# A change to a kernel

A Trainium2 kernel in raw Bass. Each change is traced through the code before it is run; then its result is given, and at the end why.

## The inputs

From the reference program:

~~~python
D_MODEL = 1024
BATCH = 1
SEQ = 128
DEPTH = 2
DEC_BATCH = 1
DEC_SEQ = 128
PAST_LEN = 128
GRID_W = 64
N_EVEN = (DEPTH + 1) // 2
N_ODD = DEPTH // 2
EPS = 1e-6
SSD_HEADS = 16
SSD_HEAD_DIM = 64
D_SSD = SSD_HEADS * SSD_HEAD_DIM
SSD_GROUPS = 2
SSD_STATE = 128
SSD_CONV = 5
SSD_CHUNK = 128
CONV_DIM = D_SSD + 2 * SSD_GROUPS * SSD_STATE
ATT_HEADS = 16
ATT_KV_HEADS = 4
ATT_REP = ATT_HEADS // ATT_KV_HEADS
ATT_HEAD_DIM = 64
D_ATT = ATT_HEADS * ATT_HEAD_DIM
ATT_KV_DIM = ATT_KV_HEADS * ATT_HEAD_DIM
WINDOW = 128
ATT_BLOCK = 128
ATT_SCALE = ATT_HEAD_DIM ** -0.5
ROPE_BASE = 10000.0
GLA_HEADS = 4
GLA_DK = D_MODEL // 2
GLA_DV = D_MODEL
GLA_HEAD_K = GLA_DK // GLA_HEADS
GLA_HEAD_V = GLA_DV // GLA_HEADS
GLA_LOWRANK = 16
GLA_GATE_NORM = 16.0
GLA_CHUNK = 64
N_EXPERT_GROUPS = 4
EXPERTS_PER_GROUP = 4
N_EXPERTS = N_EXPERT_GROUPS * EXPERTS_PER_GROUP
TOP_K = 2
D_EXPERT = 512
D_IN_EVEN = D_SSD + CONV_DIM + 2 * SSD_HEADS + D_ATT + 2 * ATT_KV_DIM
~~~

The reference program's inputs, by name, type and shape:

~~~text
x_prompt: float32 [1, 128, 1024]
x_sample: float32 [1, 128, 1024]
cache_k_attn: float32 [1, 1, 128, 4, 64]
cache_v_attn: float32 [1, 1, 128, 4, 64]
state_ssd_fwd: float32 [1, 1, 16, 64, 128]
state_ssd_bwd: float32 [1, 1, 16, 64, 128]
state_gla_fwd: float32 [1, 1, 4, 128, 256]
state_gla_bwd: float32 [1, 1, 4, 128, 256]
c: float32 [1, 1024]
c_ctx: float32 [1024]
w_ada: float32 [2, 1024, 6144]
b_ada: float32 [2, 6144]
norm_mix_w: float32 [2, 1024]
norm_ffn_w: float32 [2, 1024]
w_in_even: float32 [1, 1024, 4128]
conv_w: float32 [1, 5, 1536]
conv_b: float32 [1, 1536]
dt_bias_fwd: float32 [1, 16]
dt_bias_bwd: float32 [1, 16]
a_log_fwd: float32 [1, 16]
a_log_bwd: float32 [1, 16]
d_skip: float32 [1, 16]
ssd_norm_w: float32 [1, 1024]
attn_sink: float32 [1, 16]
w_out_even: float32 [1, 2048, 1024]
w_in_odd: float32 [1, 1024, 3104]
w_gk2_fwd: float32 [1, 16, 512]
b_gk_fwd: float32 [1, 512]
w_gk2_bwd: float32 [1, 16, 512]
b_gk_bwd: float32 [1, 512]
gla_norm_w: float32 [1, 256]
w_out_odd: float32 [1, 1024, 1024]
w_router_group: float32 [2, 1024, 4]
b_router_group: float32 [2, 4]
w_router_expert: float32 [2, 1024, 16]
b_router_expert: float32 [2, 16]
w_gate_exp: float32 [2, 16, 1024, 512]
w_up_exp: float32 [2, 16, 1024, 512]
w_down_exp: float32 [2, 16, 512, 1024]
final_norm_w: float32 [1024]
~~~

## The kernel

This version passes the check below. Parts that the changes do not touch are left out, as marked.

~~~python
from contextlib import ExitStack
import numpy as np
import concourse.bass as bass
from concourse import mybir
F32 = mybir.dt.float32
ACT = mybir.ActivationFunctionType
ALU = mybir.AluOpType
AX = mybir.AxisListType
P = 128
D = 1024
KT = D // P
T = 256
NS = 2
GRID_W = 64
EPS = 1e-6
HEADS, HP, NST = 16, 64, 128
CONV_TILES = 12
TAPS = 5
KVH = 4
SCALE = 0.125
LOWRANK = 16
GH, GK, GV, CH = 4, 128, 256, 64
GLA_SCALE = float(GK) ** -0.5
NE, FE = 16, 512
FT = FE // P
CHUNK = 2048
RING = 6
PER_EXPERT = 6
PAIRS = NE // 2
CAP = 64
PAIR_ORDER = [(a, c) for a in range(2) for c in range(4)] + [(a, c) for a in range(2) for c in (4, 5)]
assert 2 * PER_EXPERT % RING == 0 and RING >= PER_EXPERT
COMBOS = ((0, 0, 0), (0, 0, 1), (0, 1, 1), (0, 1, 0), (1, 0, 0), (1, 1, 1))
BADA, NMIX, NFFN = 0, 96, 112
CONVW, CONVB, SSDN, GLAN, FINN, CVEC, CCTX = 128, 188, 200, 208, 210, 218, 226
(IDENT, ONES, MEAN_D, MEAN_V, LE, GE, GT, LT, BLE, BGE, BGT, BLT, COS, SIN, ROT, IOTA) = range(16)
NCONST = 17
ADA = 384
FAR = 1024.0
# ... lines 40 to 64 left out
DTX, DTA, DTT, DTE, DTU, DTL, DT, TE, WS = 0, 64, 128, 192, 256, 320, 384, 448, 480
CBM = 512
MX, NEGM, RSUM, SNKD, SNKE, RINV = 0, 16, 32, 48, 64, 80
(LG, GMAX, OHG, GEX, EPR, EL, EMX, OH1, P2, M2, OH2, DEN, GPR, LOC, CMB, VAL, VMX, SEL, RK, CNT) = \
    (0, 40, 48, 56, 64, 96, 104, 120, 128, 136, 144, 152, 156, 160, 192, 224, 232, 256, 288, 320)
def build(nc, A, O):
    with ExitStack() as ctx:
        def sb(name, shape):
            return ctx.enter_context(nc.sbuf_tensor(name, shape, F32))
        sems = {}
        def S(name):
            if name not in sems:
                sems[name] = ctx.enter_context(nc.semaphore(name))
            return sems[name]
        ring = sb("ring", [P, RING, CHUNK])
        cst = sb("cst", [P, NCONST, P])
# ... lines 81 to 85 left out
        mods = sb("mods", [P, 2, 48, NS])
# ... lines 87 to 109 left out
        need = ctx.enter_context(nc.sbuf_tensor("need", [P, 2], mybir.dt.int32))
        pref = sb("pref", [P, 4])
        eps = sb("eps", [P, 1])
        ps = ctx.enter_context(nc.psum_tensor("ps", [P, 8, 512], F32))
        zero = rows[:, :, :].rearrange("p a b -> p (a b)")
        def C(n):
            return cst[:, n, :]
        def W(i):
            return wide[:, i, :]
# ... lines 119 to 122 left out
        U = xpf[:, 0:2048]
        KTC, KTL, KTP = xpf[:, 0:512], xpf[:, 512:1024], xpf[:, 1024:1536]
        QR, KR = xpf[:, 1536:2560], xpf[:, 2560:3072]
        ATT = xpf[:, 0:1024].rearrange("p (s h t) -> p s h t", s=NS, h=GH)
        ATB = xpf[:, 1024:2048].rearrange("p (s h t) -> p s h t", s=NS, h=GH)
        CT = W(0).rearrange("p (i t) -> p i t", i=PAIRS)
        DISP, DISW = W(2), W(3)
        HG = W(1)[:, 0:1024].rearrange("p (k c) -> p k c", k=KT)
        YS = W(1)[:, 1024:2048]
        HACT = W(4)[:, 0:512].rearrange("p (a f c) -> p a f c", a=2, f=FT)
        SIL = W(4)[:, 512:1024].rearrange("p (a f c) -> p a f c", a=2, f=FT)
        YT = W(5)[:, 0:1024].rearrange("p (m a c) -> p m a c", m=KT, a=2)
        O_HG = W(4)[:, 1024:1536].rearrange("p (k c) -> p k c", k=KT)
        O_ACT, O_SIL = (W(4)[:, c:c + 256].rearrange("p (f c) -> p f c", f=FT) for c in (1536, 1792))
        O_YT = W(5)[:, 1024:1536].rearrange("p (m c) -> p m c", m=KT)
        O_CT = W(5)[0:CAP, 1536:1792]
        O_DISP, O_DISW = W(5)[:, 1792:1920], W(5)[:, 1920:2048]
        O_YS = W(1)[0:CAP, 0:1024]
        def tk(s):
            return slice(s * P, (s + 1) * P)
        def heads(ap, n=HEADS):
            return ap.rearrange("p (h w) -> p h w", h=n)
        w_in = (A["w_in_even"][0], A["w_in_odd"][0])
        w_out = (A["w_out_even"][0], A["w_out_odd"][0])
        IN = ([1024 + 256 * i for i in range(6)] + [3616, 3872] + [2592 + 256 * i for i in range(4)]
              + [256 * i for i in range(4)],
              [256 * i for i in range(12)])
        n_ada = 6 * D // 256
        n_first = 2 * D // 256
        n_out = (w_out[0].shape[0] // 256, w_out[1].shape[0] // 256)
        per_pair = n_ada // PAIRS
        a_slots = ((W(0), W(1), W(3)), tuple(x[:, :, :].rearrange("p k t -> p (k t)") for x in (zs, yatt, qT)))
        a_sums = (W(4).rearrange("p (c g n) -> p c g n", c=4, g=NS), xbf[:, 0:3 * 512].rearrange("p (c g n) -> p c g n", c=3, g=NS))
        def dve_tiles(n):
            return 5 if n < n_first else 6 if n < n_ada else KT
        def summed(n, rounds=0):
            return rounds * (per_pair * KT * NS) + NS * sum(dve_tiles(x) for x in range(n + 1))
        pos, at = {}, 0
        for name, n in (("in0", len(IN[0])), ("out0", n_out[0]), ("moe0", NE * PER_EXPERT), ("in1", len(IN[1])), ("out1", n_out[1]), ("moe1", NE * PER_EXPERT)):
            pos[name] = at
            at += n
        def slot(n, k):
            return ring[:, n % RING, :].rearrange("p (k n) -> p k n", k=k)
        def wait_landed(pe, n, rounds=0):
            pe.wait_ge(S(f"landed{n % RING}"), rounds * 16 + 16 * (n // RING + 1))
        def stepper(eng, name):
            count = [0]
            def step(ins):
                count[0] += 1
                ins.then_inc(S(name), 1)
                eng.wait_ge(S(name), count[0])
            return step
        def place(i, n):
            return (i % 2) * (n // 2) + i // 2
        def mm(pe, out, lhsT, rhs, first, last, shared=False):
            return pe.matmul(out, lhsT, rhs, start=first, stop=last, skip_group_check=shared)
        block = ctx.enter_context(nc.Block())
        @block.sync
        def _(sp):
            def load(n, src, k, rounds=0):
                sp.dma_start(slot(n, k), src).then_inc(S(f"landed{n % RING}"), 16)
            def wait_free(n, rounds=0):
                sp.wait_ge(S("slot_used"), rounds * RING + (n + 1 - RING))
            def ada(l, c):
                if l == 0:
                    n, rounds = c, 0
                else:
                    n, (rounds, c) = n_ada + c[1], (c[0], c[0] * per_pair + c[1])
                if l or n >= 3:
                    sp.wait_ge(S("mac_summed"), rounds * per_pair + (n - 2))
                src = A["w_ada"][l].rearrange("(k p) n -> p k n", p=P)[:, :, bass.ds(c * 256, 256)]
                sp.dma_start(a_slots[l][n % 3].rearrange("p (k n) -> p k n", k=KT), src).then_inc(S(f"ada_landed{n % 3}"), 16)
            def w_in_load(l, j):
                n = pos[f"in{l}"] + j
                if n >= RING:
                    wait_free(n)
                load(n, w_in[l][:, IN[l][j]:IN[l][j] + 256].rearrange("(k p) n -> p k n", p=P), KT)
# ... lines 200 to 205 left out
            for l in range(2):
# ... lines 207 to 214 left out
                wd = A["w_down_exp"][l].rearrange("e (j k p) d -> p e j k d", p=P, k=2)
                def expert(e, c, n):
                    if c < 4:
                        src = wgu[c // 2][:, bass.ds(e, 1), :, (c % 2) * 256:(c % 2 + 1) * 256]
                        return slot(n, KT), src.rearrange("p a k f -> p (a k) f")
                    src = wd[:, bass.ds(e, 1), c - 4, :, :]
                    return slot(n, 2), src.rearrange("p a k d -> p (a k) d")
                if l == 0:
                    sp.wait_ge(S("slot_used"), pos["out0"] + n_out[0])
                with sp.Fori(0, PAIRS) as i:
                    for n, (a, c) in enumerate(PAIR_ORDER):
                        if l == 0 and n in (2, 4, 6):
                            ada(1, (i, n // 2 - 1))
                        wait_free(base + n, i * (2 * PER_EXPERT // RING))
                        dst, src = expert(i * 2 + a, c, base + n)
                        sp.dma_start(dst, src).then_inc(S(f"landed{(base + n) % RING}"), 16)
                sp.wait_ge(S("need"), l + 1)
                most = sp.value_load(need[0:1, l:l + 1], min_val=0, max_val=T)
                with sp.If(most > CAP):
                    sp.wait_ge(S("slot_used"), base + NE * PER_EXPERT)
                    with sp.Fori(0, NE) as e:
                        with sp.Fori(1, T // CAP) as r:
                            it = e * (T // CAP - 1) + r
                            for c in range(PER_EXPERT):
                                sp.wait_ge(S(f"o{l}_used"), it * PER_EXPERT + (c + 1 - PER_EXPERT))
                                dst, src = expert(e, c, c)
                                sp.dma_start(dst, src).then_inc(S(f"o{l}_landed{c}"), 16)
                    sp.wait_ge(S(f"o{l}_used"), (NE * (T // CAP - 1) + 1) * PER_EXPERT)
            for s in range(NS):
                sp.wait_ge(S("y_tok"), 2 * s + 2)
                sp.dma_start(O[s][0], xtok[:, s, :]).then_inc(S("y_stored"), 16)
            sp.wait_ge(S("y_stored"), 32)
        O_STEPS = 6
        SMALL = 16 * (7 + 8 + 2 + 1 + 4)
        @block.gpsimd
        def _(pool):
            def load(dst, src):
                pool.dma_start(dst, src).then_inc(S("small_in"), 16)
            def spread(src, n):
                return src.rearrange("(a n) -> a n", a=1).broadcast_to([P, n])
# ... lines 255 to 291 left out
        def _(pe):
            def used(ins):
                ins.then_inc(S("slot_used"), 1)
            def turn(out, in_, n=P):
                return pe.transpose(out, in_, cst[0:n, IDENT, 0:n])
# ... lines 297 to 305 left out
            def ada(bank, col, sums, n, rounds=0):
                direct = range(dve_tiles(n), KT)
                if direct:
                    w = a_slots[0][n % 3].rearrange("p (k n) -> p k n", k=KT)
                    pe.wait_ge(S(f"ada_landed{n % 3}"), 16 * (n // 3 + 1))
                for m in range(2):
                    for k in direct:
                        mm(pe, ps[:, bank, col + 2 * m:col + 2 * m + 2], w[:, k, m * P:(m + 1) * P], csilu[:, k, :], k == direct[0], False, shared=True)
                    if m == 0:
                        pe.wait_ge(S("mac"), summed(n, rounds))
                    for g in range(NS):
                        last = mm(pe, ps[:, bank, col + 2 * m + g:col + 2 * m + g + 1], sums[:, g, m * P:(m + 1) * P], cst[:, ONES, 0:1], not direct, True, shared=True)
                last.then_inc(S("mac_summed"), 1)
            def ada0(n):
                ada(0, ADA + 4 * n, a_sums[0][:, n % 4], n)
            def norm(i):
                pe.wait_ge(S("sq"), i + 1)
                if i == 0:
                    pe.wait_ge(S("mods"), 1)
                for k in range(KT):
                    last = mm(pe, ps[:, 0, 0:T], C(MEAN_D), hT[:, k, :], k == 0, k == KT - 1)
                last.then_inc(S("ss"), 1)
            def project(n, b, by_token):
                wait_landed(pe, n)
                for m in range(2):
                    for k in range(KT):
                        if by_token:
                            last = mm(pe, ps[:, b, m * T:(m + 1) * T], hT[:, k, tk(m)], slot(n, KT)[:, k, :], k == 0, k == KT - 1)
                        else:
                            last = mm(pe, ps[:, b, m * T:(m + 1) * T], slot(n, KT)[:, k, m * P:(m + 1) * P], hT[:, k, :], k == 0, k == KT - 1)
                used(last)
# ... lines 337 to 349 left out
            def out_project(l, src):
                for c in range(n_out[l]):
                    n = pos[f"out{l}"] + c
                    wait_landed(pe, n)
                    for k in range(2):
                        t = 2 * c + k
                        for m in range(KT):
                            last = mm(pe, ps[:, 4 + m // 2, (m % 2) * T:(m % 2 + 1) * T], slot(n, 2)[:, k, m * P:(m + 1) * P],
                                      src(t), t == 0 and m % 2 == 0, t == 2 * n_out[l] - 1, shared=True)
                    used(last)
# ... lines 360 to 551 left out
            def moe(l):
# ... lines 553 to 578 left out
                    last.then_inc(S("ct_raw"), 1)
                pe.wait_ge(S("ct"), 4 * l + 4)
                base = pos[f"moe{l}"]
                def gate_up(bank, x, n0, wait, mark, cap=CAP):
                    for c in range(4):
                        wait(n0 + c)
                        for m in range(2):
                            o = (c // 2) * FT * cap + (2 * (c % 2) + m) * cap
                            for k in range(KT):
                                last = mm(pe, ps[:, bank, o:o + cap], slot(n0 + c, KT)[:, k, m * P:(m + 1) * P], x[:, k, :], k == 0, k == KT - 1)
                        mark(last)
                def down(bank, x, n0, wait, mark, cap=CAP):
                    wait(n0)
                    wait(n0 + 1)
                    for m in range(KT):
                        for f in range(FT):
                            last = mm(pe, ps[:, bank, m * cap:(m + 1) * cap], slot(n0 + f // 2, 2)[:, f % 2, m * P:(m + 1) * P], x[:, f, :], f == 0, f == FT - 1)
                            if m == KT - 1 and f % 2:
                                mark(last)
                def gather(i):
                    for k in range(KT):
                        for s in range(NS):
                            last = mm(pe, ps[:, k // 4, (k % 4) * P:(k % 4 + 1) * P], xtok[:, s, k * P:(k + 1) * P],
                                      DISP[:, bass.ds(i * P + s * D, P)], s == 0, s == 1)
                    last.then_inc(S("gathered"), 1)
                def turn_out():
                    for k in range(KT):
                        last = turn(ps[:, k // 4, (k % 4) * P:(k % 4 + 1) * P], YT[:, k].rearrange("p a c -> p (a c)"))
                    last.then_inc(S("ys_raw"), 1)
                def scatter(i):
                    for m in range(KT):
                        last = mm(pe, ps[:, 4 + m // 2, (m % 2) * T:(m % 2 + 1) * T], YS[:, m * P:(m + 1) * P],
                                  CT[:, bass.ds(i, 1), :], False, False, shared=True)
                    last.then_inc(S("scattered"), 1)
                def pair(i, first=False, final=False):
                    def wait(n):
                        wait_landed(pe, n, i * (2 * PER_EXPERT // RING))
                    done = i + (l * PAIRS)
                    pe.wait_ge(S("hg"), done * 2 + 2)
                    if not first:
                        pe.wait_ge(S("yt0"), done)
                    gate_up(2, HG[:, :, 0:CAP], base, wait, used)
                    if not first:
                        pe.wait_ge(S("yt1"), done)
                        turn_out()
                    gate_up(3, HG[:, :, CAP:2 * CAP], base + 4, wait, used)
                    pe.wait_ge(S("hact"), done * 2 + 1)
                    if l == 0:
                        for c in range(per_pair):
                            ada(2, 4 * c, a_sums[1][:, c], n_ada + c, i)
                    if not first:
                        pe.wait_ge(S("ys"), done * 2)
                        scatter(i - 1)
                    if not final:
                        gather(i + 1)
                    if l == 0:
                        pe.wait_ge(S("mods"), i + 3)
                    down(2, HACT[:, 0], base + 8, wait, used)
                    pe.wait_ge(S("hact"), done * 2 + 2)
                    down(3, HACT[:, 1], base + 10, wait, used)
                gather(0)
                pair(0, first=True)
                with pe.Fori(1, PAIRS - 1) as i:
                    pair(i)
                pair(PAIRS - 1, final=True)
                pe.wait_ge(S("yt0"), (l + 1) * PAIRS)
                pe.wait_ge(S("yt1"), (l + 1) * PAIRS)
                turn_out()
                pe.wait_ge(S("ys"), (l + 1) * PAIRS * 2)
                scatter(PAIRS - 1)
                pe.wait_ge(S("need"), l + 1)
                most = pe.value_load(need[0:1, l:l + 1], min_val=0, max_val=T)
                with pe.If(most > CAP):
                    pe.sem_inc(S(f"o{l}_used"), PER_EXPERT)
                    with pe.Fori(0, NE) as e:
                        with pe.Fori(1, T // CAP) as r:
                            it = e * (T // CAP - 1) + r
                            def wait(n):
                                pe.wait_ge(S(f"o{l}_landed{n % RING}"), it * 16)
                            def mark(ins):
                                ins.then_inc(S(f"o{l}_used"), 1)
                            pe.wait_ge(S(f"o{l}_v"), it * O_STEPS + (1 - O_STEPS))
                            for k in range(KT):
                                for s in range(NS):
                                    last = mm(pe, ps[:, 0, k * CAP:(k + 1) * CAP], xtok[:, s, k * P:(k + 1) * P],
                                              O_DISP[:, s * CAP:(s + 1) * CAP], s == 0, s == 1)
                            last.then_inc(S(f"o{l}_p"), 1)
                            for s in range(NS):
                                last = mm(pe, ps[0:CAP, 1, tk(s)], O_DISW[:, s * CAP:(s + 1) * CAP], C(IDENT), True, True)
                            last.then_inc(S(f"o{l}_p"), 1)
                            pe.wait_ge(S(f"o{l}_v"), it * O_STEPS + (3 - O_STEPS))
                            gate_up(2, O_HG, 0, wait, mark)
                            pe.wait_ge(S(f"o{l}_v"), it * O_STEPS + (4 - O_STEPS))
                            down(3, O_ACT, 4, wait, mark)
                            pe.wait_ge(S(f"o{l}_v"), it * O_STEPS + (5 - O_STEPS))
                            for k in range(KT):
                                last = mm(pe, ps[0:CAP, k // 4, (k % 4) * P:(k % 4 + 1) * P], O_YT[:, k, :], C(IDENT), True, True)
                            last.then_inc(S(f"o{l}_p"), 1)
                            pe.wait_ge(S(f"o{l}_v"), it * O_STEPS)
                            for m in range(KT):
                                last = mm(pe, ps[:, 4 + m // 2, (m % 2) * T:(m % 2 + 1) * T], O_YS[:, m * P:(m + 1) * P],
                                          O_CT, False, False, shared=True)
                            last.then_inc(S(f"o{l}_p"), 1)
            pe.wait_ge(S("csilu"), 2)
            for n in range(n_first):
# ... lines 684 to 699 left out
        def _(act):
            def load(dst, src, name):
                act.dma_start(dst, src).then_inc(S(name), 16)
# ... lines 703 to 722 left out
            def norm(i):
                act.wait_ge(S("x_ready"), i + 1)
                if i == 3:
                    act.wait_ge(S("gla_stored"), 32)
                act.activation(hT[:, :, :], xT[:, :, :], ACT.Square).then_inc(S("sq"), 1)
                act.wait_ge(S("eps"), 1)
                act.wait_ge(S("ss"), i + 1)
                act.activation(rstd[:, 0, :], ps[:, 0, 0:T], ACT.Sqrt, bias=eps[:, :]).then_inc(S("rms"), 1)
# ... lines 731 to 847 left out
            def moe(l):
# ... lines 849 to 852 left out
                for g in range(4):
                    act.wait_ge(S("htok_raw"), 4 * l + g + 1)
                    act.activation(xtok[:, g // 2, (g % 2) * 512:(g % 2 + 1) * 512], ps[:, g, :], ACT.Copy).then_inc(S("htok"), 1)
                for q in range(4):
                    act.wait_ge(S("ct_raw"), 4 * l + q + 1)
                    act.activation(W(0)[:, q * 512:(q + 1) * 512], ps[:, q, :], ACT.Copy).then_inc(S("ct"), 1)
                base = pos[f"moe{l}"]
                def hg(n):
                    act.wait_ge(S("gathered"), n)
                    act.activation(W(1)[:, 0:512], ps[:, 0, :], ACT.Copy).then_inc(S("hg"), 1)
                def ys(n):
                    act.wait_ge(S("ys_raw"), n)
                    act.activation(YS[:, 0:512], ps[:, 0, :], ACT.Copy).then_inc(S("ys"), 1)
                def silu(i, a):
                    act.wait_ge(S("slot_used"), i * (2 * PER_EXPERT) + (base + 4 * a + 4))
                    act.activation(SIL[:, a], ps[:, 2 + a, 0:256].rearrange("p (f c) -> p f c", f=FT), ACT.Silu).then_inc(S("sil"), 1)
                def pair(i, first=False, final=False):
                    done = i + (l * PAIRS)
                    silu(i, 0)
                    if not first:
                        ys(done)
                    silu(i, 1)
                    if not final:
                        hg(done + 2)
                    act.wait_ge(S("slot_used"), i * (2 * PER_EXPERT) + (base + 10))
                    act.activation(YT[:, :, 0, :], ps[:, 2, :].rearrange("p (m c) -> p m c", m=KT), ACT.Copy).then_inc(S("yt0"), 1)
                hg(l * PAIRS + 1)
                pair(0, first=True)
                with act.Fori(1, PAIRS - 1) as i:
                    pair(i)
                pair(PAIRS - 1, final=True)
                ys((l + 1) * PAIRS)
                act.wait_ge(S("need"), l + 1)
                most = act.value_load(need[0:1, l:l + 1], min_val=0, max_val=T)
                with act.If(most > CAP):
                    with act.Fori(1, NE * (T // CAP - 1) + 1) as it:
                        act.wait_ge(S(f"o{l}_used"), it * PER_EXPERT + 4)
                        act.activation(O_SIL, ps[:, 2, 0:256].rearrange("p (f c) -> p f c", f=FT), ACT.Silu).then_inc(S(f"o{l}_a"), 1)
            norm(0)
            even()
            norm(1)
# ... lines 894 to 899 left out
            for g in range(4):
                act.wait_ge(S("y_turned"), g + 1)
                act.activation(xtok[:, g // 2, (g % 2) * 512:(g % 2 + 1) * 512], ps[:, 1 + g, :], ACT.Copy).then_inc(S("y_tok"), 1)
            act.wait_ge(S("cache_stored"), 32)
        @block.vector
        def _(dve):
            step = stepper(dve, "dve_step")
            tt, ts, stt = dve.tensor_tensor, dve.tensor_scalar, dve.scalar_tensor_tensor
            def t2(c, n, s=NS):
                return tiny[:, c:c + s * n].rearrange("p (s n) -> p s n", s=s)
# ... lines 910 to 922 left out
            dve.wait_ge(S("x_ready"), 1)
            def ada(l, n, rounds=0):
                src = a_slots[l][n % 3].rearrange("p (k n) -> p k n", k=KT)
                dve.wait_ge(S(f"ada_landed{n % 3}"), rounds * 16 + 16 * (n // 3 + 1))
                before = (n - 3) if l == 0 else (n - 2)
                if before > 0:
                    dve.wait_ge(S("mac_summed"), rounds * per_pair + before)
                start = summed(n - 1) if n else 0
                for k in range(dve_tiles(n)):
                    for g in range(NS):
                        out = a_sums[l][:, n % 4 if l == 0 else n % 3, g]
                        c = csilu[:, k, g:g + 1]
                        if k:
                            dve.wait_ge(S("mac"), rounds * (per_pair * KT * NS) + (start + 2 * k + g - 1))
                            ins = stt(out, src[:, k, :], c, out, ALU.mult, ALU.add)
                        else:
                            ins = ts(out, src[:, k, :], c, None, ALU.mult)
                        ins.then_inc(S("mac"), 1)
            def scales(l, c, w):
                return stt(mods[:, l, c:c + 8], mods[:, l, c:c + 8], 1.0,
                           feat[:, w + 8 * l:w + 8 * l + 8][:, :, None].broadcast_to([P, 8, NS]), ALU.add, ALU.mult)
            def ada0_done(n0, n1):
                dve.wait_ge(S("mac_summed"), n1)
                tt(mods[:, 0, 2 * n0:2 * n1], ps[:, 0, ADA + 4 * n0:ADA + 4 * n1].rearrange("p (r s) -> p r s", s=NS),
                   feat[:, BADA + 2 * n0:BADA + 2 * n1][:, :, None].broadcast_to([P, 2 * (n1 - n0), NS]), ALU.add).then_inc(S("mods"), 1)
                dve.wait_ge(S("mods"), 1 if n0 == 0 else 2)
                step(scales(0, *((8, NMIX) if n0 == 0 else (32, NFFN))))
            def norm(i):
                dve.wait_ge(S("rms"), i + 1)
                step(dve.reciprocal(rstd[:, 0, :], rstd[:, 0, :]))
                step(tt(hT[:, :, :], xT[:, :, :], rstd[:, 0:1, :].broadcast_to([P, KT, T]), ALU.mult))
                if i == 4:
                    for k in range(KT):
                        last = ts(hT[:, k, :], hT[:, k, :], feat[:, FINN + k:FINN + k + 1], None, ALU.mult)
                        if k < KT - 1:
                            step(last)
                else:
                    l, c = i // 2, 24 * (i % 2)
                    for k in range(KT):
                        for s in range(NS):
                            last = ts(hT[:, k, tk(s)], hT[:, k, tk(s)], mods[:, l, c + 8 + k, s:s + 1], mods[:, l, c + k, s:s + 1], ALU.mult, ALU.add)
                            if (k, s) != (KT - 1, 1):
                                step(last)
                last.then_inc(S("h_ready"), 1)
                dve.wait_ge(S("h_ready"), i + 1)
            def residual(l, c, count):
                for k in range(KT):
                    for s in range(NS):
                        last = stt(xT[:, k, tk(s)], ps[:, 4 + k // 2, (k % 2) * T + s * P:(k % 2) * T + (s + 1) * P],
                                   mods[:, l, c + k, s:s + 1], xT[:, k, tk(s)], ALU.mult, ALU.add)
                        if (k, s) != (KT - 1, 1):
                            step(last)
                last.then_inc(S("x_ready"), 1)
                dve.wait_ge(S("x_ready"), count)
# ... lines 977 to 1078 left out
                    def eo(c):
                        return tiny[:, c:c + nh].rearrange("p (a i) -> p a i", a=2)
# ... lines 1081 to 1110 left out
                    def h4(i):
                        return W(i)[:, c * 512:(c + 1) * 512].rearrange("p (h t) -> p h t", h=GH)
# ... lines 1113 to 1161 left out
            def first_of_max(dst, src, mx):
                p4 = pref[:, None, :].broadcast_to([P, NS, 4])
                step(tt(t2(VAL, 4), src, mx.broadcast_to([P, NS, 4]), ALU.is_equal))
                step(tt(t2(VAL, 4), t2(VAL, 4), p4, ALU.mult))
                step(dve.tensor_reduce(tiny[:, VMX:VMX + 2], t2(VAL, 4), AX.X, ALU.max))
                step(tt(dst, t2(VAL, 4), t2(VMX, 1).broadcast_to([P, NS, 4]), ALU.is_equal))
            def moe(l):
# ... lines 1169 to 1222 left out
                base = pos[f"moe{l}"]
                def hg(n):
                    dve.wait_ge(S("gathered"), n)
                    dve.tensor_copy(W(1)[:, 512:1024], ps[:, 1, :]).then_inc(S("hg"), 1)
                def ys(n):
                    dve.wait_ge(S("ys_raw"), n)
                    dve.tensor_copy(YS[:, 512:1024], ps[:, 1, :]).then_inc(S("ys"), 1)
                def hidden(done, a):
                    dve.wait_ge(S("sil"), done * 2 + (a + 1))
                    tt(HACT[:, a], SIL[:, a], ps[:, 2 + a, 256:512].rearrange("p (f c) -> p f c", f=FT), ALU.mult).then_inc(S("hact"), 1)
                def pair(i, first=False, final=False):
                    done = i + (l * PAIRS)
                    if l == 0:
                        ada(1, n_ada, i)
                        ada(1, n_ada + 1, i)
                    hidden(done, 0)
                    if not first:
                        ys(done)
                    if l == 0:
                        ada(1, n_ada + 2, i)
                    hidden(done, 1)
                    if l == 0:
                        n = 2 * per_pair
                        dve.wait_ge(S("mac_summed"), i * per_pair + (n_ada + per_pair))
                        tt(mods[:, 1, bass.ds(i * n, n), :], ps[:, 2, 0:2 * n].rearrange("p (r s) -> p r s", s=NS),
                           feat[:, bass.ds(i * n + (BADA + 48), n)][:, :, None].broadcast_to([P, n, NS]), ALU.add).then_inc(S("mods"), 1)
                    if not final:
                        hg(done + 2)
                    dve.wait_ge(S("slot_used"), i * (2 * PER_EXPERT) + (base + 12))
                    dve.tensor_copy(YT[:, :, 1, :], ps[:, 3, :].rearrange("p (m c) -> p m c", m=KT)).then_inc(S("yt1"), 1)
                hg(l * PAIRS + 1)
                pair(0, first=True)
                with dve.Fori(1, PAIRS - 1) as i:
                    pair(i)
                pair(PAIRS - 1, final=True)
                ys((l + 1) * PAIRS)
                if l == 0:
                    dve.wait_ge(S("mods"), 2 + PAIRS)
                    step(scales(1, 8, NMIX))
                    step(scales(1, 32, NFFN))
                dve.wait_ge(S("scattered"), PAIRS * (l + 1))
                dve.wait_ge(S("need"), l + 1)
                most = dve.value_load(need[0:1, l:l + 1], min_val=0, max_val=T)
                with dve.If(most > CAP):
                    with dve.Fori(0, NE) as e:
                        with dve.Fori(1, T // CAP) as r:
# ... lines 1269 to 1273 left out
                            tt(dp, iota[:, None, :].broadcast_to([P, NS, CAP]), rk.broadcast_to([P, NS, CAP]), ALU.is_equal).then_inc(S(f"o{l}_d"), 1)
                            dve.wait_ge(S(f"o{l}_d"), it)
                            tt(dw, dp, cw.broadcast_to([P, NS, CAP]), ALU.mult).then_inc(S(f"o{l}_v"), 1)
                            dve.wait_ge(S(f"o{l}_p"), it * 4 + (1 - 4))
                            dve.tensor_copy(O_HG, ps[:, 0, :].rearrange("p (k c) -> p k c", k=KT)).then_inc(S(f"o{l}_v"), 1)
                            dve.wait_ge(S(f"o{l}_p"), it * 4 + (2 - 4))
                            dve.tensor_copy(O_CT, ps[0:CAP, 1, 0:T]).then_inc(S(f"o{l}_v"), 1)
                            dve.wait_ge(S(f"o{l}_a"), it)
                            tt(O_ACT, O_SIL, ps[:, 2, 256:512].rearrange("p (f c) -> p f c", f=FT), ALU.mult).then_inc(S(f"o{l}_v"), 1)
                            dve.wait_ge(S(f"o{l}_used"), it * PER_EXPERT + PER_EXPERT)
                            dve.tensor_copy(O_YT, ps[:, 3, :].rearrange("p (m c) -> p m c", m=KT)).then_inc(S(f"o{l}_v"), 1)
                            dve.wait_ge(S(f"o{l}_p"), it * 4 + (3 - 4))
                            dve.tensor_copy(O_YS, ps[0:CAP, 0:2, :].rearrange("p a b -> p (a b)")).then_inc(S(f"o{l}_v"), 1)
                            dve.wait_ge(S(f"o{l}_p"), it * 4)
                residual(l, 40, 2 * l + 3)
            dve.wait_ge(S("csilu"), 2)
# ... lines 1290 to 1301 left out
_INS = ['x_prompt', 'x_sample', 'cache_k_attn', 'cache_v_attn', 'state_ssd_fwd', 'state_ssd_bwd', 'state_gla_fwd',
# ... lines 1303 to 1306 left out
_OUTS = [(1, 128, 1024), (1, 128, 1024), (1, 1, 128, 4, 64), (1, 1, 128, 4, 64), (1, 1, 16, 64, 128), (1, 1, 16, 64, 128),
         (1, 1, 4, 128, 256), (1, 1, 4, 128, 256)]
def kernel(**inputs):
# ... lines 1310 to 1313 left out
    for name in _INS:
        a = np.ascontiguousarray(inputs[name])
        arrays[f"in_{name}_dram"] = a
        args[name] = nc.dram_tensor(f"in_{name}_dram", a.shape, F32, kind="ExternalInput").ap()
    arrays["in_consts_dram"] = constants()
    args["consts"] = nc.dram_tensor("in_consts_dram", (P, NCONST, P), F32, kind="ExternalInput").ap()
    outs = [nc.dram_tensor(f"out_{i}_dram", shape, F32, kind="ExternalOutput").ap() for i, shape in enumerate(_OUTS)]
# ... lines 1321 to 1324 left out
~~~

## The check

Each version is built for the chip and then run in the instruction-level simulator with its race detector on. The run must end, and the outputs must be finite and agree with the reference within bounds. A version can fail by a data race, a semaphore race, a deadlock, NaN or inf, wrong values, a read of memory that it has not written, or a refusal by the build. The simulator fills memory that was never written with NaN and refuses most reads of bytes that still belong to an earlier tile.

## Change 1, to the kernel above

~~~diff
--- before.py
+++ after.py
@@ -28,7 +28,7 @@
 PER_EXPERT = 6
 PAIRS = NE // 2
 CAP = 64
-PAIR_ORDER = [(a, c) for a in range(2) for c in range(4)] + [(a, c) for a in range(2) for c in (4, 5)]
+PAIR_ORDER = [(a, c) for c in range(PER_EXPERT) for a in range(2)]
 assert 2 * PER_EXPERT % RING == 0 and RING >= PER_EXPERT
 COMBOS = ((0, 0, 0), (0, 0, 1), (0, 1, 1), (0, 1, 0), (1, 0, 0), (1, 1, 1))
 BADA, NMIX, NFFN = 0, 96, 112
@@ -129,12 +129,11 @@
         DISP, DISW = W(2), W(3)
         HG = W(1)[:, 0:1024].rearrange("p (k c) -> p k c", k=KT)
         YS = W(1)[:, 1024:2048]
-        HACT = W(4)[:, 0:512].rearrange("p (a f c) -> p a f c", a=2, f=FT)
-        SIL = W(4)[:, 512:1024].rearrange("p (a f c) -> p a f c", a=2, f=FT)
-        YT = W(5)[:, 0:1024].rearrange("p (m a c) -> p m a c", m=KT, a=2)
+        HACT, SIL = W(4)[:, 0:FE], W(4)[:, FE:2 * FE]
+        HT = W(5)[:, 0:FE].rearrange("p (f c) -> p f c", f=FT)
         O_HG = W(4)[:, 1024:1536].rearrange("p (k c) -> p k c", k=KT)
-        O_ACT, O_SIL = (W(4)[:, c:c + 256].rearrange("p (f c) -> p f c", f=FT) for c in (1536, 1792))
-        O_YT = W(5)[:, 1024:1536].rearrange("p (m c) -> p m c", m=KT)
+        O_ACT, O_SIL = W(5)[0:CAP, 512:1024], W(5)[0:CAP, 1024:1536]
+        O_HT = W(4)[:, 1536:1792].rearrange("p (f c) -> p f c", f=FT)
         O_CT = W(5)[0:CAP, 1536:1792]
         O_DISP, O_DISW = W(5)[:, 1792:1920], W(5)[:, 1920:2048]
         O_YS = W(1)[0:CAP, 0:1024]
@@ -215,8 +214,8 @@
                 wd = A["w_down_exp"][l].rearrange("e (j k p) d -> p e j k d", p=P, k=2)
                 def expert(e, c, n):
                     if c < 4:
-                        src = wgu[c // 2][:, bass.ds(e, 1), :, (c % 2) * 256:(c % 2 + 1) * 256]
-                        return slot(n, KT), src.rearrange("p a k f -> p (a k) f")
+                        src = wgu[c // 2][:, bass.ds(e, 1), 4 * (c % 2):4 * (c % 2) + 4, :]
+                        return slot(n, 4), src.rearrange("p a k f -> p (a k) f")
                     src = wd[:, bass.ds(e, 1), c - 4, :, :]
                     return slot(n, 2), src.rearrange("p a k d -> p (a k) d")
                 if l == 0:
@@ -579,32 +578,35 @@
                     last.then_inc(S("ct_raw"), 1)
                 pe.wait_ge(S("ct"), 4 * l + 4)
                 base = pos[f"moe{l}"]
-                def gate_up(bank, x, n0, wait, mark, cap=CAP):
-                    for c in range(4):
-                        wait(n0 + c)
-                        for m in range(2):
-                            o = (c // 2) * FT * cap + (2 * (c % 2) + m) * cap
-                            for k in range(KT):
-                                last = mm(pe, ps[:, bank, o:o + cap], slot(n0 + c, KT)[:, k, m * P:(m + 1) * P], x[:, k, :], k == 0, k == KT - 1)
-                        mark(last)
-                def down(bank, x, n0, wait, mark, cap=CAP):
-                    wait(n0)
-                    wait(n0 + 1)
-                    for m in range(KT):
-                        for f in range(FT):
-                            last = mm(pe, ps[:, bank, m * cap:(m + 1) * cap], slot(n0 + f // 2, 2)[:, f % 2, m * P:(m + 1) * P], x[:, f, :], f == 0, f == FT - 1)
-                            if m == KT - 1 and f % 2:
-                                mark(last)
+                def gate_or_up(bank, xs, n0, wait, mark):
+                    na = len(xs)
+                    for c in range(2):
+                        for a in range(na):
+                            wait(n0 + c * na + a)
+                        for k in range(4):
+                            for a, x in enumerate(xs):
+                                last = mm(pe, ps[a * CAP:(a + 1) * CAP, bank, :], x[:, 4 * c + k, :], slot(n0 + c * na + a, 4)[:, k, :],
+                                          c == 0 and k == 0, c == 1 and k == 3)
+                                if k == 3:
+                                    mark(last)
+                def down(bank, xs, n0, wait, mark):
+                    na = len(xs)
+                    for c in range(2):
+                        for a in range(na):
+                            wait(n0 + c * na + a)
+                        for k in range(2):
+                            for b in range(2):
+                                for a, x in enumerate(xs):
+                                    last = mm(pe, ps[a * CAP:(a + 1) * CAP, bank + b, :], x[:, 2 * c + k, :],
+                                              slot(n0 + c * na + a, 2)[:, k, b * 512:(b + 1) * 512], c == 0 and k == 0, c == 1 and k == 1)
+                                    if k == 1 and b == 1:
+                                        mark(last)
                 def gather(i):
                     for k in range(KT):
                         for s in range(NS):
                             last = mm(pe, ps[:, k // 4, (k % 4) * P:(k % 4 + 1) * P], xtok[:, s, k * P:(k + 1) * P],
                                       DISP[:, bass.ds(i * P + s * D, P)], s == 0, s == 1)
                     last.then_inc(S("gathered"), 1)
-                def turn_out():
-                    for k in range(KT):
-                        last = turn(ps[:, k // 4, (k % 4) * P:(k % 4 + 1) * P], YT[:, k].rearrange("p a c -> p (a c)"))
-                    last.then_inc(S("ys_raw"), 1)
                 def scatter(i):
                     for m in range(KT):
                         last = mm(pe, ps[:, 4 + m // 2, (m % 2) * T:(m % 2 + 1) * T], YS[:, m * P:(m + 1) * P],
@@ -615,35 +617,33 @@
                         wait_landed(pe, n, i * (2 * PER_EXPERT // RING))
                     done = i + (l * PAIRS)
                     pe.wait_ge(S("hg"), done * 2 + 2)
+                    x = [HG[:, :, a * CAP:(a + 1) * CAP] for a in range(2)]
+                    gate_or_up(2, x, base, wait, used)
+                    if l == 0:
+                        pe.wait_ge(S("mods"), i + 2)
+                    gate_or_up(3, x, base + 4, wait, used)
                     if not first:
-                        pe.wait_ge(S("yt0"), done)
-                    gate_up(2, HG[:, :, 0:CAP], base, wait, used)
-                    if not first:
-                        pe.wait_ge(S("yt1"), done)
-                        turn_out()
-                    gate_up(3, HG[:, :, CAP:2 * CAP], base + 4, wait, used)
-                    pe.wait_ge(S("hact"), done * 2 + 1)
+                        pe.wait_ge(S("ys"), done * 2)
+                    if not final:
+                        gather(i + 1)
+                    pe.wait_ge(S("hact"), done + 1)
+                    for f in range(FT):
+                        last = turn(ps[:, 2, f * P:(f + 1) * P], HACT[:, f * P:(f + 1) * P])
+                    last.then_inc(S("ht_raw"), 1)
                     if l == 0:
                         for c in range(per_pair):
-                            ada(2, 4 * c, a_sums[1][:, c], n_ada + c, i)
+                            ada(3, 4 * c, a_sums[1][:, c], n_ada + c, i)
                     if not first:
-                        pe.wait_ge(S("ys"), done * 2)
                         scatter(i - 1)
+                    pe.wait_ge(S("ht"), done * 2 + 2)
                     if not final:
-                        gather(i + 1)
-                    if l == 0:
-                        pe.wait_ge(S("mods"), i + 3)
-                    down(2, HACT[:, 0], base + 8, wait, used)
-                    pe.wait_ge(S("hact"), done * 2 + 2)
-                    down(3, HACT[:, 1], base + 10, wait, used)
+                        pe.wait_ge(S("hg"), done * 2 + 4)
+                    down(0, [HT[:, :, a * CAP:(a + 1) * CAP] for a in range(2)], base + 8, wait, used)
                 gather(0)
                 pair(0, first=True)
                 with pe.Fori(1, PAIRS - 1) as i:
                     pair(i)
                 pair(PAIRS - 1, final=True)
-                pe.wait_ge(S("yt0"), (l + 1) * PAIRS)
-                pe.wait_ge(S("yt1"), (l + 1) * PAIRS)
-                turn_out()
                 pe.wait_ge(S("ys"), (l + 1) * PAIRS * 2)
                 scatter(PAIRS - 1)
                 pe.wait_ge(S("need"), l + 1)
@@ -667,13 +667,14 @@
                                 last = mm(pe, ps[0:CAP, 1, tk(s)], O_DISW[:, s * CAP:(s + 1) * CAP], C(IDENT), True, True)
                             last.then_inc(S(f"o{l}_p"), 1)
                             pe.wait_ge(S(f"o{l}_v"), it * O_STEPS + (3 - O_STEPS))
-                            gate_up(2, O_HG, 0, wait, mark)
+                            gate_or_up(2, [O_HG], 0, wait, mark)
+                            gate_or_up(3, [O_HG], 2, wait, mark)
                             pe.wait_ge(S(f"o{l}_v"), it * O_STEPS + (4 - O_STEPS))
-                            down(3, O_ACT, 4, wait, mark)
+                            for f in range(FT):
+                                last = mm(pe, ps[:, 1, f * CAP:(f + 1) * CAP], O_ACT[:, f * P:(f + 1) * P], cst[0:CAP, IDENT, 0:CAP], True, True)
+                            last.then_inc(S(f"o{l}_p"), 1)
                             pe.wait_ge(S(f"o{l}_v"), it * O_STEPS + (5 - O_STEPS))
-                            for k in range(KT):
-                                last = mm(pe, ps[0:CAP, k // 4, (k % 4) * P:(k % 4 + 1) * P], O_YT[:, k, :], C(IDENT), True, True)
-                            last.then_inc(S(f"o{l}_p"), 1)
+                            down(2, [O_HT], 4, wait, mark)
                             pe.wait_ge(S(f"o{l}_v"), it * O_STEPS)
                             for m in range(KT):
                                 last = mm(pe, ps[:, 4 + m // 2, (m % 2) * T:(m % 2 + 1) * T], O_YS[:, m * P:(m + 1) * P],
@@ -860,34 +861,31 @@
                 def hg(n):
                     act.wait_ge(S("gathered"), n)
                     act.activation(W(1)[:, 0:512], ps[:, 0, :], ACT.Copy).then_inc(S("hg"), 1)
-                def ys(n):
-                    act.wait_ge(S("ys_raw"), n)
+                def ys(i):
+                    act.wait_ge(S("slot_used"), i * (2 * PER_EXPERT) + (base + 12))
                     act.activation(YS[:, 0:512], ps[:, 0, :], ACT.Copy).then_inc(S("ys"), 1)
-                def silu(i, a):
-                    act.wait_ge(S("slot_used"), i * (2 * PER_EXPERT) + (base + 4 * a + 4))
-                    act.activation(SIL[:, a], ps[:, 2 + a, 0:256].rearrange("p (f c) -> p f c", f=FT), ACT.Silu).then_inc(S("sil"), 1)
                 def pair(i, first=False, final=False):
                     done = i + (l * PAIRS)
-                    silu(i, 0)
                     if not first:
-                        ys(done)
-                    silu(i, 1)
+                        ys(i - 1)
+                    act.wait_ge(S("slot_used"), i * (2 * PER_EXPERT) + (base + 4))
+                    act.activation(SIL, ps[:, 2, :], ACT.Silu).then_inc(S("sil"), 1)
                     if not final:
                         hg(done + 2)
-                    act.wait_ge(S("slot_used"), i * (2 * PER_EXPERT) + (base + 10))
-                    act.activation(YT[:, :, 0, :], ps[:, 2, :].rearrange("p (m c) -> p m c", m=KT), ACT.Copy).then_inc(S("yt0"), 1)
+                    act.wait_ge(S("ht_raw"), done + 1)
+                    act.activation(HT[:, 0:2], ps[:, 2, 0:2 * P].rearrange("p (f c) -> p f c", f=2), ACT.Copy).then_inc(S("ht"), 1)
                 hg(l * PAIRS + 1)
                 pair(0, first=True)
                 with act.Fori(1, PAIRS - 1) as i:
                     pair(i)
                 pair(PAIRS - 1, final=True)
-                ys((l + 1) * PAIRS)
+                ys(PAIRS - 1)
                 act.wait_ge(S("need"), l + 1)
                 most = act.value_load(need[0:1, l:l + 1], min_val=0, max_val=T)
                 with act.If(most > CAP):
                     with act.Fori(1, NE * (T // CAP - 1) + 1) as it:
-                        act.wait_ge(S(f"o{l}_used"), it * PER_EXPERT + 4)
-                        act.activation(O_SIL, ps[:, 2, 0:256].rearrange("p (f c) -> p f c", f=FT), ACT.Silu).then_inc(S(f"o{l}_a"), 1)
+                        act.wait_ge(S(f"o{l}_used"), it * PER_EXPERT + 2)
+                        act.activation(O_SIL, ps[0:CAP, 2, :], ACT.Silu).then_inc(S(f"o{l}_a"), 1)
             norm(0)
             even()
             norm(1)
@@ -1224,38 +1222,34 @@
                 def hg(n):
                     dve.wait_ge(S("gathered"), n)
                     dve.tensor_copy(W(1)[:, 512:1024], ps[:, 1, :]).then_inc(S("hg"), 1)
-                def ys(n):
-                    dve.wait_ge(S("ys_raw"), n)
+                def ys(i):
+                    dve.wait_ge(S("slot_used"), i * (2 * PER_EXPERT) + (base + 12))
                     dve.tensor_copy(YS[:, 512:1024], ps[:, 1, :]).then_inc(S("ys"), 1)
-                def hidden(done, a):
-                    dve.wait_ge(S("sil"), done * 2 + (a + 1))
-                    tt(HACT[:, a], SIL[:, a], ps[:, 2 + a, 256:512].rearrange("p (f c) -> p f c", f=FT), ALU.mult).then_inc(S("hact"), 1)
                 def pair(i, first=False, final=False):
                     done = i + (l * PAIRS)
+                    if not first:
+                        ys(i - 1)
                     if l == 0:
-                        ada(1, n_ada, i)
-                        ada(1, n_ada + 1, i)
-                    hidden(done, 0)
-                    if not first:
-                        ys(done)
-                    if l == 0:
-                        ada(1, n_ada + 2, i)
-                    hidden(done, 1)
+                        for c in range(per_pair):
+                            ada(1, n_ada + c, i)
+                    dve.wait_ge(S("sil"), done + 1)
+                    dve.wait_ge(S("slot_used"), i * (2 * PER_EXPERT) + (base + 8))
+                    tt(HACT, SIL, ps[:, 3, :], ALU.mult).then_inc(S("hact"), 1)
+                    if not final:
+                        hg(done + 2)
+                    dve.wait_ge(S("ht_raw"), done + 1)
+                    dve.tensor_copy(HT[:, 2:4], ps[:, 2, 2 * P:4 * P].rearrange("p (f c) -> p f c", f=2)).then_inc(S("ht"), 1)
                     if l == 0:
                         n = 2 * per_pair
                         dve.wait_ge(S("mac_summed"), i * per_pair + (n_ada + per_pair))
-                        tt(mods[:, 1, bass.ds(i * n, n), :], ps[:, 2, 0:2 * n].rearrange("p (r s) -> p r s", s=NS),
+                        tt(mods[:, 1, bass.ds(i * n, n), :], ps[:, 3, 0:2 * n].rearrange("p (r s) -> p r s", s=NS),
                            feat[:, bass.ds(i * n + (BADA + 48), n)][:, :, None].broadcast_to([P, n, NS]), ALU.add).then_inc(S("mods"), 1)
-                    if not final:
-                        hg(done + 2)
-                    dve.wait_ge(S("slot_used"), i * (2 * PER_EXPERT) + (base + 12))
-                    dve.tensor_copy(YT[:, :, 1, :], ps[:, 3, :].rearrange("p (m c) -> p m c", m=KT)).then_inc(S("yt1"), 1)
                 hg(l * PAIRS + 1)
                 pair(0, first=True)
                 with dve.Fori(1, PAIRS - 1) as i:
                     pair(i)
                 pair(PAIRS - 1, final=True)
-                ys((l + 1) * PAIRS)
+                ys(PAIRS - 1)
                 if l == 0:
                     dve.wait_ge(S("mods"), 2 + PAIRS)
                     step(scales(1, 8, NMIX))
@@ -1279,11 +1273,12 @@
                             dve.wait_ge(S(f"o{l}_p"), it * 4 + (2 - 4))
                             dve.tensor_copy(O_CT, ps[0:CAP, 1, 0:T]).then_inc(S(f"o{l}_v"), 1)
                             dve.wait_ge(S(f"o{l}_a"), it)
-                            tt(O_ACT, O_SIL, ps[:, 2, 256:512].rearrange("p (f c) -> p f c", f=FT), ALU.mult).then_inc(S(f"o{l}_v"), 1)
+                            dve.wait_ge(S(f"o{l}_used"), it * PER_EXPERT + 4)
+                            tt(O_ACT, O_SIL, ps[0:CAP, 3, :], ALU.mult).then_inc(S(f"o{l}_v"), 1)
+                            dve.wait_ge(S(f"o{l}_p"), it * 4 + (3 - 4))
+                            dve.tensor_copy(O_HT, ps[:, 1, 0:T].rearrange("p (f c) -> p f c", f=FT)).then_inc(S(f"o{l}_v"), 1)
                             dve.wait_ge(S(f"o{l}_used"), it * PER_EXPERT + PER_EXPERT)
-                            dve.tensor_copy(O_YT, ps[:, 3, :].rearrange("p (m c) -> p m c", m=KT)).then_inc(S(f"o{l}_v"), 1)
-                            dve.wait_ge(S(f"o{l}_p"), it * 4 + (3 - 4))
-                            dve.tensor_copy(O_YS, ps[0:CAP, 0:2, :].rearrange("p a b -> p (a b)")).then_inc(S(f"o{l}_v"), 1)
+                            dve.tensor_copy(O_YS, ps[0:CAP, 2:4, :].rearrange("p a b -> p (a b)")).then_inc(S(f"o{l}_v"), 1)
                             dve.wait_ge(S(f"o{l}_p"), it * 4)
                 residual(l, 40, 2 * l + 3)
             dve.wait_ge(S("csilu"), 2)
~~~

### Trace

1. The diff, in order.
- `PAIR_ORDER`: a pair's ring order becomes c-major, with the two experts alternating.
- Views: `HACT`, `SIL` = W(4)[0:512], [512:1024]. `HT` = W(5)[0:512]. `O_ACT`, `O_SIL` move to W(5)[0:64, 512:1536]. `O_HT` = W(4)[1536:1792].
- SP `expert`: chunks c < 4 become four k-rows of 512 columns.
- PE: `gate_or_up` and `down` put tokens on partitions, with gate in bank 2, up in bank 3 and down in banks 0 and 1. Transposes of `HACT` go to bank 2, `ada` to bank 3. Semaphores `ht_raw` and `ht` are new; `yt0`, `yt1`, `ys_raw` go.
- ACT and DVE: `ys` waits on `slot_used`, SiLU and product cover 512 columns, and the `HT` copy is split between them.
- Overflow path: tokens on partitions too, with one expert and down in banks 2 and 3, and recounted `o_used`.

2. Ring order. The list gives n = 2c + a. Slots 0..3 are gate, 4..7 up, 8..11 down. `gate_or_up(2, x, base)` reads n0 + 2c + a, so base+0,1 then base+2,3; up starts at base+4 and `down` at base+8. A chunk is 4 * 512 = 2048 floats, equal to `CHUNK`. Marks fall at k == 3, a = 0 then 1, and in `down` at k == 1, b == 1, a = 0 then 1, so `slot_used` rises in slot order. Does `wait_free` still protect a slot? For n = 6 it asks 12i + base + 1, the first gate slot's mark. The Trainium skill's TensorE page says matmuls complete in program order, so that mark covers every earlier read. The definition of `wgu` is left out; its index order is not guessed.

3. Shapes. `HG` slice [128,64] times slot [128,512] gives [64,512] at partition 0 or 64, one whole bank. The two experts write different quadrants, so each `start` clears only its own expert's bits. `turn` takes [128 tokens,128] into ps[:, 2, 128f:128f+128], and `HT` keeps (a c) order. `down` yields tokens by 1024 columns in banks 0 and 1, and `YS` copies 512 from each, which matches `CT` in `scatter`.

4. Can `HG` be overwritten early? ACT and DVE write it after `gathered` >= done+2, and the PE issues that gather after both projections. Pair 0: `hg` >= 2, gate, up, gather(1), `hg` reaches 4, then `down(0, ...)` after `hg >= done * 2 + 4`. Pair 3: `ys` >= 6 closes the earlier reads of banks 0 and 1 before gather(4). Pair 7 has no gather, and `ys` >= 14 covers banks 0 and 1 directly. In layer 1, done starts at 8 and the counts of 16 carried over fit: `hg` >= 18.

5. `YS`: `ys(i - 1)` waits for `slot_used` >= 12(i-1) + base + 12, the last `down` mark. The previous `scatter` precedes that `down` on the PE, so its `YS` read is over. `SIL` is rewritten after the same wait, and `down` followed `hact`, so the product had read it. `HT` is rewritten after `ht_raw`, issued after the previous `down`.

6. Does DVE's three-`ada` block ahead of the product deadlock? The third load is issued at n = 6 after load n = 5, whose `wait_free` asks 12i + base, already met by pair i-1's end. DVE's own `mac_summed` wait for c = 0 is 3i + 22, the first sum of pair i-1. PE needs `mods` >= i+2 before up: two from `ada0_done` plus i finished pairs. No cycle.

7. Bank 3: the product reads it after `slot_used` +8, and PE `ada(3, ...)` follows `hact` >= done+1. DVE reads mods after `mac_summed`, and the next up waits for `mods`. After layer 0's final pair, DVE's `mods` wait and `residual` precede `x_ready`, on which the next norm depends. Closed.

8. Bank 2. SiLU reads it after +4; the transposes wait on `hact`, which DVE raises after waiting for `sil`. The transposes end with `last.then_inc(S("ht_raw"), 1)`. Next, ACT:
`act.wait_ge(S("ht_raw"), done + 1)`, then reads `ps[:, 2, 0:2 * P]`.
DVE:
`dve.wait_ge(S("ht_raw"), done + 1)`, then reads `ps[:, 2, 2 * P:4 * P]`.
Is either ordered after the other? Pair 0: both queues pass `hg(2)`, one from bank 0 and one from bank 1, and both wait for `ht_raw` = 1. ACT's copy raises `ht`, DVE's copy raises `ht`, and only the PE waits for `ht` (>= 2). No line makes one engine wait for the other. Pairs 3 and 7 repeat this with values 4 and 8, so it occurs in every pair.
The columns are disjoint, and the destinations `HT[:, 0:2]` and `HT[:, 2:4]` are disjoint, so no bytes clash. The bank and all four quadrants are the same. The Trainium skill's PSUM page says ScalarE and VectorE reading one bank and quadrant together raise `PSUM_COLLISION`, disjoint columns and read against read included. The earlier code kept such copies apart: `hg` and `ys` use banks 0 and 1, and the `YT` halves used banks 2 and 3; `hidden` followed `sil`. This pair is an unordered bank conflict.

9. Overflow path. `o_v` per trip: dw 1, `O_HG` 2, `O_CT` 3, `O_ACT` 4, `O_HT` 5, `O_YS` 6. PE waits for 1, 3, 4, 5, 6. `o_p`: gather 1, ct 2, transposes 3, scatter 4; DVE waits for 1, 2, 3, 4. At it = 1, `o_used` starts at 6; ACT waits for 8 (gate), DVE for 10 (up) and 12 (down). The transpose writes 4 * 64 = 256 columns of bank 1 after `O_CT` has been read. `down(2, ...)` overwrites banks 2 and 3 only after `O_ACT` has consumed both. Views are disjoint: W(5) 512..1024, 1024..1536, 1536..1792, 1792..2048. ACT and DVE never share a bank unordered here, because DVE waits for `o_a`, and ACT's next SiLU waits for `o_used` marks that the PE makes only after its wait for `O_YS` (6 of `o_v`).

10. Operands: the product takes one PSUM input and one SBUF input, PSUM writes are fp32 matmul or transpose outputs, and no GpSimd access is added. SBUF does not grow. Every new name is written before its first read.

11. Weighing. Data flow, ring counts and both semaphore protocols close. What remains is the split `HT` copy from bank 2, released to two engines by one increment in every pair, starting with pair 0 of layer 0. No byte is shared, so the outcome depends on the check counting two reads of one bank as a conflict; the chip rule does. The forecast is a PSUM bank conflict at the first pair's `HT` copies, with a pass possible if only writes are counted.

Verdict before the run: it fails with a data race (chance of passing: 40 in 100).

### Result

The version failed with a data race.

~~~text
PsumBankConflict: PSUM bank conflict (core 0): Activation READ(ps) and the earlier DVE READ(ps) both use PSUM bank 2, partitions 0-31, and nothing orders them: the earlier instruction is DVE instruction #581 and engine Activation is only synchronized with DVE instructions through #579.
Prior Instruction I-4968 : DVE TensorCopy wait:S[ht_raw]>=1 out=[dt.float32@wide_set+10496:[[12288, 128], [1, 256]]] in=[dt.float32@ps_set+1280:[[4096, 128], [1, 256]]]  update:S[ht]++1
Current Instruction I-3550 : ACT Activation wait:S[ht_raw]>=1 out=[dt.float32@wide_set+10240:[[12288, 128], [1, 256]]] in=[dt.float32@ps_set+1024:[[4096, 128], [1, 256]], 0, 1, 0] func=ActivationFunctionType.Copy  update:S[ht]++1
~~~

## Trying a fix

Step 8 found it. Both copies passed `ht_raw` >= 1 and read bank 2: ACT at ps_set+1024 (`ps[:, 2, 0:2 * P]`), DVE at ps_set+1280, disjoint halves. Activation knew DVE only through #579, short of the copy, #581. One copy must wait for the other.

~~~diff
--- before.py
+++ after.py
@@ -1239,4 +1239,5 @@
                         hg(done + 2)
                     dve.wait_ge(S("ht_raw"), done + 1)
+                    dve.wait_ge(S("ht"), done * 2 + 1)
                     dve.tensor_copy(HT[:, 2:4], ps[:, 2, 2 * P:4 * P].rearrange("p (f c) -> p f c", f=2)).then_inc(S("ht"), 1)
                     if l == 0:
~~~

`ht` stands at done * 2 after the earlier pairs, and DVE adds its own increment only after the new wait, so done * 2 + 1 can only come from ACT's copy of this pair. ACT's path to that copy waits for nothing DVE does later, so no cycle forms. The PE still waits for done * 2 + 2, and ACT's next increment follows that. The risk left is a fault later in the run, in layer 1 or the overflow path. Chance of passing: 85 in 100.

The patched version passed the check.

The run confirms that one wait on `ht` ends the conflict and that the version then passes. Nothing printed shows whether the run took the overflow path under `most > CAP`, so the pass alone does not bear out that path's counts. The patched version was not run on a chip. The patch cures the fault: DVE's copy now follows ACT's. The split and both new semaphores stay, and the overlap of the two copies is given up. No other printed pair of ACT and DVE reads needs the same mend.

## Why change 1 failed

Two engines may not access one PSUM bank and quadrant unordered, even when both only read. The rule is the check's, and the Trainium skill's PSUM page states it for the chip. The split copy is new with the change, so no earlier wait covered it; the `YT` copies that it replaces had a bank each.

A chip would be harmed when the reads overlap: that page measured ScalarE-read with VectorE-read raising `PSUM_COLLISION`, mostly with wrong data. This kernel on a chip: not run.

The trace in hindsight. The forecast was right, and step 8 decided it. Step 11 left open "a pass possible if only writes are counted"; the message reports READ against READ, so that doubt is settled. The pass of the patched version also agrees with steps 4 to 7, whose lines it left unchanged, though it settles nothing about a chip. Step 9 rests on its own count of the printed lines, because the run is not shown to have entered the overflow path. Step 2 set aside the index order of `wgu`, whose definition is left out, and did not guess.

To carry over. When a change lets ScalarE and VectorE both read one PSUM bank in the same quadrant, check that some wait orders the two reads; disjoint columns do not separate them.
